# Two-layer trunk: windowed pooling mixer, then sliding-window attention with gating

A Trainium2 kernel in Tile, and a series of changes to it. Each change is traced through the code, then its result is given.

The first layer normalises 1024 tokens of width 1024, mixes them over pooling windows with gates and projects them back; the second does gated attention in which each query sees at most 128 keys and a sink. Matrix products run on TensorE, mostly with fp32 operands split into a high and a low part, three products per term, and the input projections use a Strassen-type scheme of seven block products per weight pair. Partial results go through DRAM scratch tensors such as `q_dram`, `z_dram` and `h1_dram`. Tiles share slots by tag (nine W, twelve t3 in the second layer, sixteen U, eight PSUM banks), and the framework derives the semaphore waits from the recorded reads and writes. In the last loop iteration b projects and finishes block b - 1 while it attends block b and scores block b + 1.

## The kernel

This version passes the check below. Parts that the changes do not touch are left out, as marked.

~~~python
import contextlib
from fractions import Fraction
import concourse.bass as bass
import concourse.tile as tile
from concourse import mybir
from concourse.masks import make_identity
from concourse._compat import with_exitstack
F32 = mybir.dt.float32
F32R = mybir.dt.float32r
BF16 = mybir.dt.bfloat16
I32 = mybir.dt.int32
AF = mybir.ActivationFunctionType
ALU = mybir.AluOpType
AX = mybir.AxisListType
PSUM = bass.MemoryType.PSUM
P = 128
D = 1024
S = 1024
KT = D // P
NB = S // P
HALF = 512
WINDOWS = (2, 4, 8, 16)
HD = 64
NH = 16
EPS = 1e-5
NEG = -3.0e38
INV_FREQ = (1.0, 0.1939227432012558, 0.03760603070259094, 0.007292664609849453,
            0.0014142135623842478, 0.00027424818836152554, 5.3182957344688475e-05,
            1.0313385246263351e-05)
WARM = 8
W_BUFS = 9
T3_BUFS = 14
LEAD = 3
AHEAD = 6
AHEAD1 = 9
WO_FIRST = [(0, 0), (1, 0), (0, 1), (1, 1)]
WO_PLAN = {(1, 0, 0): [(0, 2)], (1, 0, 2): [(1, 2)], (1, 0, 4): [(0, 3)], (1, 0, 6): [(1, 3)]}
STEPS = (1, 3, 4, 6)
PI_DIGITS = "3.14159265358979323846264338327950288419716939937510582097494459230781640628620899"
C_G1, C_G2, C_PS, C_W0, C_W1, C_W2, C_BZ, C_BO, C_BQ = (8 * i for i in range(9))
NCOL = 72
# ... lines 42 to 51 left out
def _sin_cos_coeffs():
    pi = Fraction(PI_DIGITS)
    s, c, fact = [], [], Fraction(1)
    for n in range(0, 16):
        if n:
            fact *= n
        t = pi ** n / fact * (-1) ** (n // 2)
        (s if n % 2 else c).append(float(t))
    return s[:7], c[:8]
@with_exitstack
def trunk(ctx, tc, x, xT, g1, pos, cols, w_in, w_pool, w_out, w_l1, b_kv, sinks, w_o, g_fin, out):
    nc = tc.nc
    mm, tr = nc.tensor.matmul, nc.tensor.transpose
    act = nc.scalar.activation
    tt, stt, ts = nc.vector.tensor_tensor, nc.vector.scalar_tensor_tensor, nc.vector.tensor_scalar
    ptt = nc.gpsimd.tensor_tensor
    const = ctx.enter_context(tc.tile_pool(name="const", bufs=1))
    h1_dram = tc.dram_tile([2, D // 32, HALF, 32], F32, name="h1_dram")
    c_dram = tc.dram_tile([AHEAD, 2, P, HALF], F32, name="c_dram")
    o_dram = tc.dram_tile([16, 2, P, HALF], F32, name="o_dram")
    c1_dram = tc.dram_tile([AHEAD1, 2, P, HALF], F32, name="c1_dram")
    q_dram = tc.dram_tile([2, HD, NH, S], F32, name="q_dram")
    z_dram = tc.dram_tile([KT, P, S], F32, name="z_dram")
    pools = {}
    turn = [0]
    def psA(name=None):
        if "l1" in pools:
            return psB()
        turn[0] += 1
        return pools["ps"].tile([P, HALF], F32, name=name or ("psA", "psD")[turn[0] % 2], bufs=2)
    def psB(dtype=F32):
        return pools["ps"].tile([P, HALF], dtype, name="psB", bufs=4)
    colt = const.tile([P, NCOL], F32, name="colt")
    ident = const.tile([P, P], F32, name="ident")
    make_identity(nc, ident)
    identr = const.tile([P, P], F32R, name="identr")
    nc.vector.tensor_copy(out=identr, in_=ident)
    ones = const.tile([P, P], F32, name="ones")
    nc.gpsimd.memset(ones, 1.0)
    onesr = const.tile([P, P], F32R, name="onesr")
    nc.vector.tensor_copy(out=onesr, in_=ones)
    warm = const.tile([P, 1], F32, name="warm")
    act(out=warm, in_=ones[:, 0:1], func=AF.Silu)
    umask = const.tile([P, 1, P], I32, name="umask")
# ... lines 96 to 98 left out
    cinv = const.tile([P, 16], F32, name="cinv")
    for i in range(16):
        nc.gpsimd.memset(cinv[:, i:i + 1], 1.0 / (i + 1))
    rcol0 = const.tile([P, NB], F32, name="rcol0")
    rcol1 = const.tile([P, NB], F32, name="rcol1")
    def col(base, i):
        return colt[:, base + i:base + i + 1]
    def rsqrt_mean(pool, out_ap, sums, n, part=None):
        v = pool.tile([P, 8], F32, name="rs_v", bufs=2)[:, :n]
        y = pool.tile([P, 8], F32, name="rs_y", bufs=2)[:, :n]
        a = pool.tile([P, 8], F32, name="rs_a", bufs=2)[:, :n]
        if n == 1:
            h = pool.tile([P, 1], F32, name="rs_h", bufs=2)
            for dst, c in ((v, 1.0), (h, -0.5)):
                ts(out=dst, in0=sums, scalar1=part, scalar2=c / D, op0=ALU.add, op1=ALU.mult)
        else:
            ts(out=v, in0=sums, scalar1=1.0 / D, scalar2=EPS, op0=ALU.mult, op1=ALU.add)
        ts(out=y.bitcast(I32), in0=v.bitcast(I32), scalar1=-0.5, scalar2=float(0x5F3759DF),
           op0=ALU.mult, op1=ALU.add)
        for it in range(3):
            z = out_ap if it == 2 else y
            if n == 1:
                ts(out=a, in0=y, scalar1=y, scalar2=h, op0=ALU.mult, op1=ALU.mult)
                ts(out=z, in0=a, scalar1=1.5, scalar2=y, op0=ALU.add, op1=ALU.mult)
            else:
                tt(out=a, in0=y, in1=y, op=ALU.mult)
                stt(out=a, in0=a, scalar=-0.5, in1=v, op0=ALU.mult, op1=ALU.mult)
                stt(out=z, in0=a, scalar=1.5, in1=y, op0=ALU.add, op1=ALU.mult)
    def diag_r(rcol, s):
        r = rcol[:, 4 * s:4 * s + 4]
        rh = const.tile([P, 4], F32R, name="rh", bufs=2)
        rl = const.tile([P, 4], F32, name="rl", bufs=2)
        nc.vector.tensor_copy(out=rh, in_=r)
        tt(out=rl, in0=r, in1=rh.bitcast(F32), op=ALU.subtract)
        dg = wp.tile([P, 2, 4, P], F32R, name="W")
        for i, v in enumerate((rh.bitcast(F32), rl)):
            tt(out=dg[:, i], in0=ident.unsqueeze(1).to_broadcast([P, 4, P]),
               in1=v.unsqueeze(2).to_broadcast([P, 4, P]), op=ALU.mult)
        return dg
    def spread_r(dg, bank):
        for i in range(2):
            mm(bank, lhsT=onesr, rhs=dg[:, i], start=(i == 0), stop=(i == 1))
        return bank
    def col_sums(acc):
        bank = psB()
        for b in range(4):
            mm(bank[:, 2 * b:2 * b + 2], lhsT=acc[:, b * P:(b + 1) * P], rhs=ones[:, 0:2],
               start=True, stop=True)
        return bank[:, 0:8].rearrange("p (b x) -> p b x", x=2)[:, :, 0]
    def split(dst_h, dst_l, src, sub=tt):
        nc.scalar.copy(out=dst_h, in_=src)
        sub(out=dst_l, in0=src, in1=dst_h.bitcast(F32), op=ALU.subtract)
    def mm3(dst, parts):
        n = len(parts)
        for i, (ah, al, bh, bl) in enumerate(parts):
            mm(dst, lhsT=ah, rhs=bh, start=(i == 0), stop=False)
            mm(dst, lhsT=ah, rhs=bl, start=False, stop=False)
            mm(dst, lhsT=al, rhs=bh, start=False, stop=(i == n - 1))
    def hs(s):
        return slice(s * HALF, (s + 1) * HALF)
    cos = const.tile([P, NB, 1, 8], F32, name="cos")
    sin = const.tile([P, NB, 1, 8], F32, name="sin")
    def rope_tables(pr):
        def rt(name, dtype=F32):
            return pr.tile([P, NB, 8], dtype, name=name)
        posi = pr.tile([P, NB], I32, name="posi")
        nc.sync.dma_start(out=posi, in_=pos)
        posf = pr.tile([P, NB, 1], F32, name="posf")
# ... lines 167 to 173 left out
        MAGIC = 1.5 * 2.0 ** 23
        tq, tr_, tf = rt("tq"), rt("tr_"), rt("tf")
        def frac(dst, src):
            ts(out=tr_, in0=src, scalar1=MAGIC, scalar2=None, op0=ALU.add)
            ts(out=tr_, in0=tr_, scalar1=-MAGIC, scalar2=None, op0=ALU.add)
            tt(out=dst, in0=src, in1=tr_, op=ALU.subtract)
# ... lines 180 to 204 left out
    sink = const.tile([P, NH], F32, name="sink")
    nsink = const.tile([P, NH], F32, name="nsink")
    bkv = const.tile([P, 256], F32, name="bkv")
    def small_loads():
        nc.sync.dma_start(out=bkv, in_=b_kv.to_broadcast([P, 256]))
        nc.sync.dma_start(out=sink, in_=sinks.to_broadcast([P, NH]))
        ts(out=nsink, in0=sink, scalar1=-1.0, scalar2=None, op0=ALU.mult)
    wp = ctx.enter_context(tc.tile_pool(name="wp", bufs=W_BUFS, side="right"))
    p0 = tc.alloc_tile_pool(name="l0", bufs=4, side="right")
    def W(shape, dtype=F32):
        return wp.tile(shape, dtype, name="W")
    def T():
        return p0.tile([P, 16 + S], F32, name="T", bufs=4)
    def t3(dtype=F32):
        return pools["t3"].tile([P, HALF], dtype, name="t3", bufs=pools.get("t3n", T3_BUFS))
    KP = [P, KT, P]
    units = [w_out[m, kh] for s in range(2) for m in range(8) for kh in range(2)]
    raws, done = [], []
    def load_to(n):
        while len(raws) < min(n, len(units)):
            raws.append(W(KP))
            nc.sync.dma_start(out=raws[-1], in_=units[len(raws) - 1])
    def split_to(n):
        load_to(n)
        while len(done) < min(n, len(units)):
            h, lo = W(KP, F32R), W(KP, F32R)
            split(h, lo, raws[len(done)])
            done.append([(h[:, k, :], lo[:, k, :]) for k in range(KT)])
    taken = [0]
    def take(ahead=1):
        i = taken[0]
        taken[0] += 1
        split_to(i + 1 + ahead)
        load_to(i + 3 + ahead)
        return done[i]
    ordered = contextlib.ExitStack()
    def order():
        ordered.enter_context(tc.manual_schedule(
            engines={mybir.EngineType.Activation, mybir.EngineType.DVE, mybir.EngineType.SP}))
    order_ = ("A11", "S2", "S1", "S3", "A12", "A22", "S4")
    class Strassen:
        def __init__(self, src, pairs, first, c_dram, bank, s1, u2, keep0):
            self.src, self.pairs, self.first, self.c_dram = src, pairs, first, c_dram
            self.bank, self.s1, self.u2, self.keep0 = bank, s1, u2, keep0
            pr = [(i, n) for j in range(0, first, 2) for n in ("A11", "A12")
                  for i in range(j, min(j + 2, first))]
            pr += [(i, n) for i in range(first) for n in order_ if n not in ("A11", "A12")]
            pr += [(i, n) for i in range(first, len(pairs)) for n in order_]
            if keep0 is False:
                for i in range(first - 1):
                    pr.remove((i, "S4"))
                    pr.insert(pr.index((i + 1, "S2")) + 1, (i, "S4"))
            self.prods, self.at = pr, {p: i for i, p in enumerate(pr)}
            self.wraw, self.wsum, self.whl, self.ops = {}, {}, {}, {}
            self.prepared, self.lead, self.made = 0, 0, {}
            self.kept, self.c_bank, self.ahead = {}, {}, {}
            self.store, self.rest, self.defer = nc.sync.dma_start, None, False
        def load_w(self, i, j):
            self.wraw[i, j] = W(KP)
            nc.sync.dma_start(out=self.wraw[i, j], in_=self.src[self.pairs[i][j]])
        def load_for(self, n):
            if n < len(self.prods):
                i, what = self.prods[n]
                if what == "A11":
                    self.load_w(i, 0)
                if i < self.first and what == "S2":
                    self.load_w(i, 0)
                    self.load_w(i, 1)
        def prepare_to(self, n):
            while self.prepared < min(n, len(self.prods)):
                at_ = self.prepared
                i, what = self.prods[at_]
                self.prepared += 1
                ahead = at_ < 2 * self.first
                wraw = self.wraw
                a11, a12 = wraw[i, 0][:, 0:4], wraw[i, 0][:, 4:8]
                if not ahead:
                    if (i, 1) not in wraw:
                        self.load_w(i, 1)
                    a21, a22 = wraw[i, 1][:, 0:4], wraw[i, 1][:, 4:8]
                if what == "S2":
                    self.wsum[i] = s1 = self.s1(i)
                    tt(out=s1, in0=a21, in1=a22, op=ALU.add)
                    tt(out=a21, in0=a11, in1=a21, op=ALU.subtract)
                    tt(out=a11, in0=s1, in1=a11, op=ALU.subtract)
                if what == "S4":
                    tt(out=a12, in0=a12, in1=a11, op=ALU.subtract)
                src = a11 if what in ("A11", "S2") else a12 if what in ("A12", "S4") else \
                    a21 if what == "S3" else a22 if what == "A22" else self.wsum[i]
                hl = W([P, 2, 4, P], F32R)
                split(hl[:, 0], hl[:, 1], src)
                self.whl[i, what] = hl
                if ahead:
                    if at_ + 2 < 2 * self.first:
                        self.load_for(at_ + 2)
                    elif at_ + 1 == 2 * self.first:
                        self.load_for(2 * self.first)
                elif i + 1 < len(self.pairs):
                    if what == "A12" or i < self.first and what == "S3":
                        self.load_w(i + 1, 0)
                    if what == "A22":
                        self.load_w(i + 1, 1)
        def product(self, dst, i, what, b, start=True):
            self.prepare_to(self.at[i, what] + 1 + self.lead)
            w, x = self.whl[i, what], self.ops[b]
            for k in range(4):
                for n, (hw, hx) in enumerate(((0, 0), (0, 1), (1, 0))):
                    mm(dst, lhsT=w[:, hw, k], rhs=x[hx][:, k], start=start and k + n == 0,
                       stop=k == 3 and n == 2, skip_group_check=not start)
        def go_ahead(self, *steps):
            for st in steps:
                i, what = self.prods[len(self.ahead)]
# ... lines 317 to 327 left out
                for f in st:
                    f()
        def pair(self, i, outs, c11, steps=((),) * 5, after=lambda: None):
            bank, product = self.bank, self.product
            def run(n):
                for f in steps[n]:
                    f()
            if i < self.first:
                p1, c = self.ahead[i, 0], self.ahead[i, 1]
                if i or not self.keep0:
                    p1, c = t3(), t3()
                    for j, t in enumerate((p1, c)):
                        nc.sync.dma_start(out=t, in_=self.ahead[i, j])
                c11(c)
            else:
                p1 = t3()
                b1 = bank()
                product(b1, i, "A11", "B11")
                nc.scalar.copy(out=p1, in_=b1)
            o12, o21, o22 = outs
            u2_ = self.u2(i)
            b2 = bank()
            product(b2, i, "S2", "T2")
            tt(out=u2_, in0=b2, in1=p1, op=ALU.add)
            self.finish_pair()
            run(0)
            b3 = bank()
            product(b3, i, "S1", "T1")
            run(1)
            b2 = bank()
            product(b2, i, "S3", "T3")
            tt(out=p1, in0=b2, in1=u2_, op=ALU.add)
            tt(out=o22, in0=b3, in1=p1, op=ALU.add)
            run(2)
            if i >= self.first:
                product(b1, i, "A12", "B21", False)
                c11(b1)
            b4 = bank()
            product(b4, i, "A22", "T4")
            tt(out=o21, in0=b4, in1=p1, op=ALU.add)
            run(3)
            def rest():
                product(b3, i, "S4", "B22", False)
                tt(out=o12, in0=b3, in1=u2_, op=ALU.add)
                run(4)
                after()
            if self.defer:
                self.rest = rest
            else:
                rest()
        def finish_pair(self):
            if self.rest:
                self.rest, f = None, self.rest
                f()
    def cast(o, src, ks):
        return [lambda k=k: nc.scalar.copy(out=o[0][:, k], in_=src[:, k]) for k in ks]
    def low(o, src, ks):
        return [lambda k=k: tt(out=o[1][:, k], in0=src[:, k], in1=o[0][:, k].bitcast(F32),
                               op=ALU.subtract) for k in ks]
    def combine(out, a, b, op, ks):
        return [lambda k=k: tt(out=out[:, k], in0=a[:, k], in1=b[:, k], op=op) for k in ks]
    HK = (slice(0, 2), slice(2, 4))
    def run(steps):
        for f in steps:
            f()
    ps0 = tc.alloc_tile_pool(name="ps0", bufs=8, space=PSUM)
    bp = tc.alloc_tile_pool(name="bp", bufs=1)
    def bank():
        return ps0.tile([P, HALF], F32, name="b")
    U, Z, CH, BZ = ({} for _ in range(4))
    pairs = []
    def add(d, i, m0, m1):
        d[i] = len(pairs)
        pairs.append((m0, m1))
# ... lines 402 to 410 left out
    st0 = Strassen(w_in, pairs, AHEAD, c_dram, bank,
                   lambda i: pools["t3"].tile([P, 4, P], F32, name="S1", bufs=2) if i else
# ... lines 413 to 415 left out
    for n in ("T1", "B22", "B21", "T3", "T2", "B11"):
        ops[n] = tuple([bp.tile([P, 4, HALF], F32R, name=f"{n}{'hl'[i]}") for i in range(2)])
    yp = tc.alloc_tile_pool(name="yp", bufs=1)
    xp = tc.alloc_tile_pool(name="xp", bufs=1, side="right")
    Y = {n: yp.tile([P, 4, HALF], F32, name=f"y{n}") for n in ("11", "21", "12", "22")}
    wu = const.tile([P, 128], F32, name="wu")
    nc.vector.memset(wu, 0.0)
    wu = wu.bitcast(BF16)
    def warm_up(n):
        wb = bank()
        for _ in range(n):
            mm(wb[:, 0:256], lhsT=wu[:, 0:P], rhs=wu, start=True, stop=True)
    order()
    ss = const.tile([P, NB], F32, name="ss0")
    xb = {}
    gB = W([P, D])
    def load_x(b):
        xb[b] = T()[:, 0:D] if b < 4 else xp.tile([P, D], F32, name=f"x{b}")
        nc.sync.dma_start(out=xb[b], in_=x[b * P:(b + 1) * P, :])
    def square(b):
        act(out=W([P, D], BF16), in_=xb[b], func=AF.Square, accum_out=ss[:, b:b + 1])
    def normed(b):
        stt(out=xb[b], in0=xb[b], scalar=rcol0[:, b:b + 1], in1=gB, op0=ALU.mult, op1=ALU.mult)
# ... lines 439 to 482 left out
    tp = tc.alloc_tile_pool(name="tp", bufs=1, side="right", reuse_waits="tile")
    ops["T4"] = tuple([tp.tile([P, 4, HALF], F32R, name=f"T4{'hl'[i]}") for i in range(2)])
# ... lines 485 to 495 left out
    pools["t3"] = tc.alloc_tile_pool(name="bt", bufs=1, reuse_waits="tile")
    st0.lead = LEAD
    spilled, last = [], []
    def spill(f, s, t):
        spilled.append(nc.sync.dma_start(out=o_dram[f, s], in_=t))
# ... lines 501 to 526 left out
    def half(t, s):
        return t[:, 16 + s * HALF:16 + (s + 1) * HALF]
    def silu_(dst, src):
        act(out=dst, in_=src, func=AF.Silu)
    def z_pair(i):
        o = [[t3(), t3()], [t3(), t3()]]
        pair(i, (o[0][1], o[1][0], o[1][1]), lambda b1: silu_(o[0][0], b1))
        for d in range(2):
            for s in range(2):
                if d or s:
                    silu_(o[d][s], o[d][s])
        return o
# ... lines 539 to 590 left out
    def gated(g, src):
        pl = [parts(t) for t in src]
        mix(g, z_pair(Z[g]), pl)
    for g in range(4):
# ... lines 595 to 600 left out
        if g == 0:
            gated(g, src)
            with tc.tile_pool(name="rope", bufs=1) as pr, tc.issue_after(spilled[-1].ins):
# ... lines 604 to 610 left out
    big = ctx.enter_context(tc.tile_pool(name="big", bufs=16, reuse_waits="tile"))
    ps = tc.alloc_tile_pool(name="ps", bufs=4, space=PSUM, reuse_waits="tile")
    pools["ps"] = ps
    def U2(dtype=F32R):
        return big.tile([P, 2, HALF], dtype, name="U")
    late = []
    r0 = tc.alloc_tile_pool(name="r0", bufs=16, reuse_waits="tile")
# ... lines 618 to 631 left out
    for f in range(15):
        raw0[f] = r0.tile([P, HALF], F32, name="r")
# ... lines 634 to 640 left out
    yp = tc.alloc_tile_pool(name="y1", bufs=1, reuse_waits="tile")
    Y = {n: yp.tile([P, 4, HALF], F32, name=f"y{n}") for n in ("11", "21", "12", "22")}
    misc = tc.alloc_tile_pool(name="misc", bufs=1, side="right", reuse_waits="tile")
    bq_ = tc.alloc_tile_pool(name="b1", bufs=1, reuse_waits="tile")
    ops1 = {n: tuple([bq_.tile([P, 4, HALF], F32R, name=f"{n}{'hl'[i]}") for i in range(2)])
            for n in ("B11", "B21")}
    def t2():
        return misc.tile([P, HALF], F32, name="t2", bufs=4)
    def T2():
        return misc.tile([P, HALF], F32, name="T", bufs=4)
    def raw1(f):
        t = misc.tile([P, HALF], F32, name="raw", bufs=6)
        nc.sync.dma_start(out=t, in_=o_dram[f, 1])
        return t
    def put_aside(s, m, h1):
        hT = T2()
        nc.vector.transpose(out=hT, in_=h1.rearrange("p (r j) -> p j r", j=16))
        nc.sync.dma_start(
            out=h1_dram[s, 4 * m:4 * m + 4].rearrange("i (r j) c -> (i r) (j c)", j=16), in_=hT)
    rrow = [None, None]
    def stats1(s, acc):
        rsqrt_mean(const, rcol1[:, 4 * s:4 * s + 4], col_sums(acc), 4)
        rrow[s] = diag_r(rcol1, s)
    def spread1(s):
        dg, rrow[s] = rrow[s], misc.tile([P, HALF], F32, name="rrow", bufs=1)
        nc.scalar.copy(out=rrow[s], in_=spread_r(dg, psB()))
    def normed1(s, y):
        rb = rrow[s].unsqueeze(1).to_broadcast([P, 2, HALF])
        return [lambda k=k: tt(out=y[:, k], in0=y[:, k], in1=rb, op=ALU.mult) for k in HK]
    acc = None
    for s in range(2):
        for m in range(8):
            xin = T2()
            nc.sync.dma_start(out=xin, in_=xT[m * P:(m + 1) * P, hs(s)])
            if s == m == 0:
                sp_order.close()
            dst = psA()
            for kh in range(2):
                w = take()
                for k in range(KT):
                    f = 8 * kh + k
                    mm(dst, lhsT=w[k][0], rhs=oHL[f][0], start=(f == 0), stop=False)
                    mm(dst, lhsT=w[k][0], rhs=oHL[f][1], start=False, stop=False)
                    mm(dst, lhsT=w[k][1], rhs=oHL[f][0], start=False, stop=(f == 15))
            if s == 1:
                y, o = (Y["11"], ops1["B11"]) if m < 4 else (Y["21"], ops1["B21"])
                if m == 0:
                    stats1(0, acc)
                elif m == 1:
                    spread1(0)
                elif m in (2, 5):
                    run(normed1(0, y))
                elif m in (3, 6):
                    run(cast(o, y, HK) + low(o, y, HK))
            if s == 0 and m == 7:
                oHL = operands(1, raw1)
            h1 = t2()
            tt(out=h1, in0=dst, in1=xin, op=ALU.add)
            act(out=Y[f"{m // 4 + 1}{s + 1}"][:, m % 4], in_=h1, func=AF.Copy, scale=col(C_G2, m))
            hb = t2()
            act(out=hb, in_=h1, func=AF.Identity, bias=col(C_BO, m))
            if m == 0:
                acc = misc.tile([P, HALF], F32, name="acc", bufs=2)
                act(out=acc, in_=h1, func=AF.Square)
            else:
                act(out=xin, in_=h1, func=AF.Square)
                tt(out=acc, in0=acc, in1=xin, op=ALU.add)
            put_aside(s, m, hb)
    st1 = Strassen(w_l1, [(8, 9)] + [(2 * i, 2 * i + 1) for i in (0, 1, 2, 3, 5, 6, 7, 8)],
                   AHEAD1, c1_dram, lambda: pools["ps"].tile([P, HALF], F32, name="b"),
                   lambda i: keep.tile([P, 4, P], F32, name="S1", bufs=1), lambda i: t3(), False)
    st1.ops.update(ops1)
    st1.load_for(0)
    st1.load_for(1)
    st1.prepare_to(2)
    ps.release()
    pools["ps"] = ps = tc.alloc_tile_pool(name="ps1", bufs=4, space=PSUM, reuse_waits="tile")
    pools["l1"] = True
    y11, y12, y21, y22 = Y["11"], Y["12"], Y["21"], Y["22"]
    class Tiles:
        def __init__(self):
            self.t = [U2(), U2()]
        def __getitem__(self, ix):
            k = ix[1]
            return self.t[k.start // 2] if isinstance(k, slice) else self.t[k // 2][:, k % 2]
    o1 = st1.ops
    st1.store = nc.scalar.dma_start
    st1.go_ahead([], [lambda: stats1(1, acc)], [lambda: spread1(1)],
                 [lambda: run(normed1(1, y22) + normed1(1, y12))])
    misc.release()
    keep = ctx.enter_context(tc.tile_pool(name="keep", bufs=1, side="right", reuse_waits="tile"))
    kT = keep.tile([P, 4, S], F32R, name="kT")
    vtok = keep.tile([P, NB, P], F32, name="vtok")
    neg = keep.tile([P, 1], F32, name="neg")
    nc.gpsimd.memset(neg, NEG)
    tp = tc.alloc_tile_pool(name="tp1", bufs=1, side="right", reuse_waits="tile")
    for n in ("T2", "T1", "T3", "T4"):
        o1[n] = (Tiles(), Tiles())
    o1["B22"] = tuple([tp.tile([P, 4, HALF], F32R, name=f"B22{'hl'[i]}") for i in range(2)])
    st1.go_ahead(combine(y12, y22, y12, ALU.subtract, HK),
                 cast(o1["T3"], y12, HK) + combine(y11, y12, y11, ALU.add, HK),
                 cast(o1["T2"], y11, HK) + low(o1["T3"], y12, HK),
# ... lines 743 to 749 left out
    pools["t3"] = ctx.enter_context(tc.tile_pool(name="t3b", bufs=1, reuse_waits="tile"))
    pools["t3n"] = 12
    st1.lead = LEAD
    p1_ = tc.alloc_tile_pool(name="l1", bufs=2, reuse_waits="tile")
# ... lines 754 to 757 left out
    def rotary(x, n, b):
# ... lines 759 to 761 left out
        t = [p1_.tile([P, n, 8], F32, name=f"rot{i}", bufs=2) for i in range(4)]
# ... lines 763 to 769 left out
    def kv(b):
# ... lines 771 to 774 left out
        kk = p1_.tile([P, 2, 1, HD], F32, name="kk")
# ... lines 776 to 778 left out
        kh = p1_.tile([P, 2, 2, HD], F32R, name="kh", bufs=3)
        kl = p1_.tile([P, 2, 2, HD], F32R, name="kl", bufs=3)
# ... lines 781 to 793 left out
    for i, src in enumerate((cos, sin)):
        ex = p1_.tile([P, NB, 8, NH], F32, name="ex")
        nc.gpsimd.tensor_copy(out=ex, in_=src.rearrange("p b o i -> p (b o) i").unsqueeze(3)
                              .to_broadcast([P, NB, 8, NH]))
        tab = p1_.tile([P, S], F32, name=f"tab{i}", bufs=1)
        for s in range(2):
# ... lines 800 to 803 left out
            nc.scalar.copy(out=tab[:, hs(s)], in_=bk)
        tabs.append(tab)
    kv_steps = [lambda: kv(0), lambda: kv(1)]
    for b in range(NB):
        if b + 2 < NB:
            kv_steps.append(lambda b=b: kv(b + 2))
        kv_steps.append(lambda b=b: transpose_k(b))
    def between(n=5):
        return [[kv_steps.pop(0)] if kv_steps else [] for _ in range(n)]
    def q_store(t, s, x, biased):
        hi, lo = t3(F32R), t3()
        if biased:
            nc.scalar.copy(out=hi, in_=x)
            tt(out=lo, in0=x, in1=hi.bitcast(F32), op=ALU.subtract)
        else:
            act(out=hi, in_=x, func=AF.Identity, bias=col(C_BQ, t))
            stt(out=lo, in0=x, scalar=col(C_BQ, t), in1=hi.bitcast(F32), op0=ALU.add,
                op1=ALU.subtract)
        for j, o in enumerate((hi.bitcast(F32), lo)):
            (nc.sync if j else nc.scalar).dma_start(out=q_dram[j, 8 * t:8 * t + 8, :, hs(s)].rearrange(
                "i h c -> (i h) c"), in_=o)
    def turn_pair(s, x1, x2):
        c, sn = tabs[0][:, hs(s)], tabs[1][:, hs(s)]
        a, b, d = t3(), t3(), t3()
        stt(out=a, in0=x1, scalar=col(C_BQ, 0), in1=c, op0=ALU.add, op1=ALU.mult)
        stt(out=b, in0=x2, scalar=col(C_BQ, 1), in1=sn, op0=ALU.add, op1=ALU.mult)
        stt(out=d, in0=x2, scalar=col(C_BQ, 1), in1=c, op0=ALU.add, op1=ALU.mult)
        stt(out=x1, in0=x1, scalar=col(C_BQ, 0), in1=sn, op0=ALU.add, op1=ALU.mult)
        tt(out=a, in0=a, in1=b, op=ALU.subtract)
        tt(out=d, in0=d, in1=x1, op=ALU.add)
        q_store(0, s, a, True)
        q_store(1, s, d, True)
    def q_pair(i):
        o = {n: t3() for n in ((0, 1), (1, 0), (1, 1))}
        def done(s):
            if i:
                for j in range(2):
                    q_store(2 * i + j, s, o[j, s], False)
            else:
                kv_steps.insert(2 + 4 * s, lambda: turn_pair(s, o[0, s], o[1, s]))
        steps = between()
        steps[3].append(lambda: done(0))
        st1.pair(1 + i, [o[0, 1], o[1, 0], o[1, 1]], lambda c: o.setdefault((0, 0), c), steps,
                 lambda: done(1))
    for i in range(4):
        q_pair(i)
    for f in kv_steps:
        f()
    p1_.release()
    pe = ctx.enter_context(tc.tile_pool(name="pe", bufs=2, reuse_waits="tile"))
    woH, woL = [None] * 16, [None] * 16
    wo_raw = {}
    def fetch_wo(n, k2):
        wo_raw[n, k2] = W([P, 2, HALF])
        nc.sync.dma_start(out=wo_raw[n, k2], in_=w_o[n, k2])
    def load_wo(n, k2):
        if (n, k2) not in wo_raw:
            fetch_wo(n, k2)
        raw = wo_raw[n, k2]
        h, lo = U2(), U2()
        split(h, lo, raw)
        for i in range(2):
            woH[8 * n + 2 * k2 + i], woL[8 * n + 2 * k2 + i] = h[:, i], lo[:, i]
    def t4(dtype=F32):
        return t3(dtype).rearrange("p (h c) -> p h c", c=P)
    qraw = {}
    def load_q(b, js):
        if (b, js) not in qraw and b < NB:
            qraw[b, js] = [t4(), t4()]
            for g, raw in enumerate(qraw[b, js]):
                h = 8 * g + 4 * js
                nc.sync.dma_start(out=raw, in_=q_dram[:, :, h:h + 4, b * P:(b + 1) * P].rearrange(
                    "a d h c -> (a d) h c"))
    def queries(b, js):
        load_q(b, js)
        res = []
        for raw in qraw.pop((b, js)):
            t = pe.tile([P, HALF], F32R, name="qT", bufs=4)
            nc.scalar.copy(out=t, in_=raw.rearrange("p h c -> p (h c)"))
            res.append(t)
        load_q(*((b, 1) if js == 0 else (b + 1, 0)))
        return res
    pts = {}
    def scores(b, js, qT):
        cols_ = slice(8 * js, 8 * js + 8)
        smax = pe.tile([P, 8], F32, name="smax")
        den = pe.tile([P, 8], F32, name="den")
        res = [pe.tile([P, 4, P], F32, name=f"pt{js}", bufs=2) for _ in range(2)]
        um = umask.to_broadcast([P, 2, P])
        def pair(g, i2):
            bank = psB()
            bv = bank.rearrange("p (h c) -> p h c", c=256)
            at = 4 * g + 2 * i2
            for i in range(2):
                lq = qT[g][:, (2 * i2 + i) * P:(2 * i2 + i + 1) * P]
                lo, dst = (0, bv[:, i, P:256]) if b == 0 else ((b - 1) * P, bv[:, i, :])
                mm(dst, lhsT=lq, rhs=kT[:, 2 * g, lo:(b + 1) * P], start=True, stop=False)
                mm(dst, lhsT=lq, rhs=kT[:, 2 * g + 1, lo:(b + 1) * P], start=False, stop=True)
            if b == 0:
                nc.vector.copy_predicated(out=bv[:, :, P:256], mask=um,
                                          data=neg.unsqueeze(1).to_broadcast([P, 2, P]))
            else:
                nc.vector.copy_predicated(out=bv[:, :, P:256], mask=um, data=bv[:, :, 0:P])
            m = smax[:, at:at + 2]
            nc.vector.tensor_reduce(out=m, in_=bv[:, :, P:256], axis=AX.X, op=ALU.max)
            for i in range(2):
                h = 8 * js + at + i
                ts(out=m[:, i:i + 1], in0=m[:, i:i + 1], scalar1=-0.125, scalar2=nsink[:, h:h + 1],
                   op0=ALU.mult, op1=ALU.min)
                act(
                    out=res[g][:, 2 * i2 + i, :], in_=bv[:, i, P:256], func=AF.Exp, scale=0.125,
                    bias=smax[:, at + i:at + i + 1], accum_out=den[:, at + i:at + i + 1])
        def norm():
            es = pe.tile([P, 8], F32, name="es")
            tt(out=es, in0=sink[:, cols_], in1=smax, op=ALU.add)
            act(out=es, in_=es, func=AF.Exp)
            tt(out=es, in0=den, in1=es, op=ALU.add)
            nc.vector.reciprocal(out=es, in_=es)
            for g in range(2):
                ptt(out=res[g], in0=res[g],
                    in1=es[:, 4 * g:4 * g + 4].unsqueeze(2).to_broadcast([P, 4, P]), op=ALU.mult)
        def last():
            pair(1, 1)
            norm()
        return res, [lambda: pair(0, 0), lambda: pair(0, 1), lambda: pair(1, 0), last]
    z_out = []
    def gates():
        for at_, s_, c in z_out:
            act(out=c, in_=c, func=AF.Silu, bias=col(C_BZ, at_))
        for at_, s_, c in z_out:
            nc.scalar.dma_start(out=z_dram[at_, :, hs(s_)], in_=c)
        z_out.clear()
    def z_pair(i, steps, then=lambda: None):
        o = {n: t3() for n in ((0, 1), (1, 0), (1, 1))}
        def most():
            z_out.extend((2 * i + j, s_, o[j, s_]) for j, s_ in ((0, 0), (1, 1), (1, 0)))
            gates()
            then()
        steps[3].append(most)
        st1.pair(5 + i, [o[0, 1], o[1, 0], o[1, 1]], lambda c: o.setdefault((0, 0), c), steps,
                 lambda: z_out.append((2 * i, 1, o[0, 1])))
    vp = {}
    vals = [[[pe.tile([P, 3, HD], F32R, name=f"v{n}{i}{j}", bufs=1) for n in "hl"]
             for j in range(3 - i)] for i in range(2)]
    for pair_ in vals[0] + vals[1]:
        for t in pair_:
            ts(out=t[:, 1], in0=ident[:, 0:HD], scalar1=0.0, scalar2=None, op0=ALU.mult)
    def values(b):
        for i in range(2 if b else 1):
            v = vtok[:, b, :]
            if i:
                v = pe.tile([P, P], F32, name="vd", bufs=1)
                ptt(out=v, in0=vtok[:, b, :], in1=vtok[:, b - 1, :], op=ALU.subtract)
            vp[b, i] = vals[i][b % (3 - i)]
            h, lo = (t[:, 0::2, :] for t in vp[b, i])
            split(h, lo, v.rearrange("p (g d) -> p g d", d=HD))
    zts = {}
    def load_z(b, js):
        if b < NB:
            zts[b, js] = zt = pe.tile([P, 4, P], F32, name="zt", bufs=2)
            nc.sync.dma_start(out=zt, in_=z_dram[4 * js:4 * js + 4, :, b * P:(b + 1) * P]
                              .rearrange("m p c -> p m c"))
    def probs(b, js):
        terms = []
        for g in range(2):
            bank = psB()
            for i in range(4):
                tr(bank[:, i * P:(i + 1) * P], pts[b, js][g][:, i, :], ident)
            h, lo = t4(F32R), t4(F32R)
            split(h, lo, bank.rearrange("p (h c) -> p h c", c=P))
            terms.append((vp[max(b - 1, 0), 0], g, h, lo))
            if b:
                own = t4(F32R), t4(F32R)
                for a, t in zip(own, (h, lo)):
                    nc.gpsimd.affine_select(out=a, in_=t.bitcast(F32), pattern=[[0, 4], [1, P]],
                                            compare_op=ALU.is_ge, fill=0.0, base=0,
                                            channel_multiplier=-1)
                terms.append((vp[b, 1], g, *own))
        return terms
    def attend(b, js, terms):
        bank = psA("psA")
        for g in range(2):
            ops = [(v[n][:, g:g + 2].rearrange("p a d -> p (a d)"), p)
                   for v, gg, h, lo in terms if gg == g
                   for n, p in ((0, h), (1, h), (0, lo))]
            for i, (v, p) in enumerate(ops):
                mm(bank, lhsT=v, rhs=p, start=(g == i == 0), stop=(g == 1 and i == len(ops) - 1))
        at = t4()
        tt(out=at, in0=bank.rearrange("p (j c) -> p j c", c=P), in1=zts.pop((b, js)), op=ALU.mult)
        if b or js:
            load_z(*((b, 1) if js == 0 else (b + 1, 0)))
        aH = pe.tile([P, 4, P], F32R, name="aH", bufs=3)
        aL = pe.tile([P, 4, P], F32R, name="aL", bufs=3)
        split(aH, aL, at)
        return aH, aL
    def weights_at(*at):
        for n, k2 in WO_PLAN.get(at, ()):
            load_wo(n, k2)
    def project(b, js, a, dst, parts, between, summed):
        for i in range(len(parts) * 4):
            n, c = parts[i // 4]
            kk = i % 4
            k = 4 * js + kk
            if i in STEPS and between:
                between.pop(0)()
            weights_at(b, js, i)
            o = dst[i // 4]
            mm(o, lhsT=a[0][:, kk, :], rhs=woH[8 * n + k][:, c], start=(k == 0), stop=False)
            mm(o, lhsT=a[0][:, kk, :], rhs=woL[8 * n + k][:, c], start=False, stop=False)
            mm(o, lhsT=a[1][:, kk, :], rhs=woH[8 * n + k][:, c], start=False, stop=(k == KT - 1))
            if js and kk == 3:
                summed(i // 4, slice(n * HALF + c.start, n * HALF + c.stop))
    def finish(b, h2, ss):
        r = pe.tile([P, 1], F32, name="rfin")
        if b == NB - 1:
# ... lines 1019 to 1021 left out
            for n in (1, 0):
                nc.sync.dma_start(out=out[b * P:(b + 1) * P, hs(n)], in_=h2[:, hs(n)])
            return
        rsqrt_mean(const, r, ss[:, 1:2], 1, ss[:, 0:1])
        act(out=h2, in_=h2, func=AF.Copy, scale=r)
        nc.scalar.dma_start(out=out[b * P:(b + 1) * P, :], in_=h2)
    halves = [(0, slice(0, HALF)), (1, slice(0, HALF))]
    thirds = [(0, slice(0, HALF)), (1, slice(0, 256)), (1, slice(256, HALF))]
    prev, terms = [], {}
    z_pair(0, [[] for _ in range(5)])
    steps = [[]]
    for js in range(2):
        pts[0, js], fs = scores(0, js, queries(0, js))
        steps += [[f] for f in fs]
    values(0)
    z_pair(1, [steps[0], steps[1] + steps[5], steps[2] + steps[6], steps[3] + steps[7],
               steps[4] + steps[8]])
    for js in range(2):
        qT = queries(1, js)
        terms = {}
        pts[1, js], fs = scores(1, js, qT)
        steps = [[f] for f in fs] + [[lambda js=js, t=terms: prev.append(attend(0, js, t[0]))]]
        steps[0 if js else 2].append(lambda js=js, t=terms: t.setdefault(0, probs(0, js)))
        if js:
            for i, a_ in enumerate(WO_FIRST):
                steps[min(2 + i // 2, 4)].append(lambda a_=a_: fetch_wo(*a_))
        z_pair(2 + js, steps, lambda js=js: load_z(0, js))
    st1.finish_pair()
    gates()
    tp.release()
    ps.release()
    pools["ps"] = ctx.enter_context(tc.tile_pool(name="ps2", bufs=4, space=PSUM,
                                                 reuse_waits="tile"))
    del pools["l1"]
    end = ctx.enter_context(tc.tile_pool(name="end", bufs=1, side="right", reuse_waits="tile"))
    gfin = end.tile([P, D], F32, name="gfin")
    nc.sync.dma_start(out=gfin, in_=g_fin.to_broadcast([P, D]))
    for n, k2 in WO_FIRST:
        load_wo(n, k2)
    for b in range(1, NB + 1):
        last = b == NB
        if not last:
            values(b)
        a, dst = [], []
        def summed(i, c):
            junk = dst[i]
            tt(out=h2[:, c], in0=dst[i], in1=h2[:, c], op=ALU.add)
            act(out=junk, in_=h2[:, c], func=AF.Square, accum_out=ss[:, i:i + 1])
            if i == 0:
                ts(out=ss[:, 0:1], in0=ss[:, 0:1], scalar1=D * EPS, scalar2=None, op0=ALU.add)
            ptt(out=h2[:, c], in0=h2[:, c], in1=gfin[:, c], op=ALU.mult)
            if last and i == 1:
                tt(out=ss[:, 0:1], in0=ss[:, 0:1], in1=ss[:, 1:2], op=ALU.add)
        for js in range(2):
            steps = []
            if js == 0:
                h2 = W([P, D])
                sb, bb = divmod(b - 1, 4)
                nc.sync.dma_start(
                    out=h2.rearrange("p (f c) -> p f c", c=32),
                    in_=h1_dram[sb, :, bb * P:(bb + 1) * P, :].rearrange("f p c -> p f c"))
                ss = pe.tile([P, 3], F32, name="ss")
            if b + 1 < NB:
                qT = queries(b + 1, js)
            if not last:
                terms = probs(b, js)
            if b + 1 < NB:
                pts[b + 1, js], steps = scores(b + 1, js, qT)
            if js == 0:
                dst = [psA("psD") for _ in range(2)]
                if last:
                    dst = [dst[0], dst[1][:, 0:256], psB()[:, 0:256]]
            project(b, js, prev[js], dst, thirds if last else halves, steps, summed)
            for f in steps:
                f()
            if not last:
                a.append(attend(b, js, terms))
        finish(b - 1, h2, ss)
        prev = a
def tile_trunk(tc, *args):
    with tc.manual_schedule(engines={mybir.EngineType.PE}):
        trunk(tc, *args)
def kernel(**inputs):
# ... lines 1105 to 1109 left out
    def stationary(w):
        k, n = w.shape
        return f(w.reshape(k // P, P, n // P, P).transpose(2, 1, 0, 3))
    def cols(v):
        return v.reshape(-1, P).T
# ... lines 1115 to 1139 left out
    args = [nc.dram_tensor(k, v.shape, mybir.dt.from_np(v.dtype), kind="ExternalInput").ap()
            for k, v in arrays.items()]
    o = nc.dram_tensor("out", (S, D), F32, kind="ExternalOutput").ap()
# ... lines 1143 to 1147 left out
~~~

## The check

Each version is built for the chip and then run in the instruction-level simulator with its race detector on. The run must end, and the outputs must be finite and agree with the reference within bounds. A version can fail by a data race (a PSUM bank conflict among them), a semaphore race, a deadlock, NaN or inf, wrong values, a read of memory that it has not written, or a refusal by the build. The simulator fills memory that was never written with NaN and refuses most reads of bytes that still belong to an earlier tile. Tile gives a tile its slot at its first write; tiles of one tag take their slots in the order in which the code first writes them, while other ready work may be reordered; a deadlock over slots is found when the kernel is built.

## Change 1, to the kernel above

~~~diff
--- before.py
+++ after.py
@@ -76,7 +76,7 @@
     turn = [0]
     def psA(name=None):
         if "l1" in pools:
-            return psB()
+            return pools["ps"].tile([P, HALF], F32, name=pools["l1"], bufs=4)
         turn[0] += 1
         return pools["ps"].tile([P, HALF], F32, name=name or ("psA", "psD")[turn[0] % 2], bufs=2)
     def psB(dtype=F32):
@@ -677,11 +677,12 @@
             dst = psA()
             for kh in range(2):
                 w = take()
-                for k in range(KT):
+                ks = [(k, n) for k in range(KT) for n in range(3)] if s or m or kh else \
+                    [(k, n) for k in range(KT) for n in (0, 2)] + [(k, 1) for k in range(KT)]
+                for k, n in ks:
                     f = 8 * kh + k
-                    mm(dst, lhsT=w[k][0], rhs=oHL[f][0], start=(f == 0), stop=False)
-                    mm(dst, lhsT=w[k][0], rhs=oHL[f][1], start=False, stop=False)
-                    mm(dst, lhsT=w[k][1], rhs=oHL[f][0], start=False, stop=(f == 15))
+                    mm(dst, lhsT=w[k][int(n == 2)], rhs=oHL[f][int(n == 1)],
+                       start=(f == n == 0), stop=(f == 15 and n == 2))
             if s == 1:
                 y, o = (Y["11"], ops1["B11"]) if m < 4 else (Y["21"], ops1["B21"])
                 if m == 0:
@@ -714,8 +715,9 @@
     st1.load_for(1)
     st1.prepare_to(2)
     ps.release()
-    pools["ps"] = ps = tc.alloc_tile_pool(name="ps1", bufs=4, space=PSUM, reuse_waits="tile")
-    pools["l1"] = True
+    pools["ps"] = ctx.enter_context(tc.tile_pool(name="ps1", bufs=4, space=PSUM,
+                                                 reuse_waits="tile"))
+    pools["l1"] = "psB"
     y11, y12, y21, y22 = Y["11"], Y["12"], Y["21"], Y["22"]
     class Tiles:
         def __init__(self):
@@ -824,15 +826,13 @@
                 "i h c -> (i h) c"), in_=o)
     def turn_pair(s, x1, x2):
         c, sn = tabs[0][:, hs(s)], tabs[1][:, hs(s)]
-        a, b, d = t3(), t3(), t3()
-        stt(out=a, in0=x1, scalar=col(C_BQ, 0), in1=c, op0=ALU.add, op1=ALU.mult)
-        stt(out=b, in0=x2, scalar=col(C_BQ, 1), in1=sn, op0=ALU.add, op1=ALU.mult)
-        stt(out=d, in0=x2, scalar=col(C_BQ, 1), in1=c, op0=ALU.add, op1=ALU.mult)
-        stt(out=x1, in0=x1, scalar=col(C_BQ, 0), in1=sn, op0=ALU.add, op1=ALU.mult)
-        tt(out=a, in0=a, in1=b, op=ALU.subtract)
-        tt(out=d, in0=d, in1=x1, op=ALU.add)
-        q_store(0, s, a, True)
-        q_store(1, s, d, True)
+        def step(t, f1, f2, op):
+            a, b = t3(), t3()
+            stt(out=a, in0=x1, scalar=col(C_BQ, 0), in1=f1, op0=ALU.add, op1=ALU.mult)
+            stt(out=b, in0=x2, scalar=col(C_BQ, 1), in1=f2, op0=ALU.add, op1=ALU.mult)
+            tt(out=a, in0=a, in1=b, op=op)
+            q_store(t, s, a, True)
+        return [lambda: step(0, c, sn, ALU.subtract), lambda: step(1, sn, c, ALU.add)]
     def q_pair(i):
         o = {n: t3() for n in ((0, 1), (1, 0), (1, 1))}
         def done(s):
@@ -866,7 +866,7 @@
             woH[8 * n + 2 * k2 + i], woL[8 * n + 2 * k2 + i] = h[:, i], lo[:, i]
     def t4(dtype=F32):
         return t3(dtype).rearrange("p (h c) -> p h c", c=P)
-    qraw = {}
+    qraw, early = {}, {}
     def load_q(b, js):
         if (b, js) not in qraw and b < NB:
             qraw[b, js] = [t4(), t4()]
@@ -875,6 +875,8 @@
                 nc.sync.dma_start(out=raw, in_=q_dram[:, :, h:h + 4, b * P:(b + 1) * P].rearrange(
                     "a d h c -> (a d) h c"))
     def queries(b, js):
+        if (b, js) in early:
+            return early.pop((b, js))
         load_q(b, js)
         res = []
         for raw in qraw.pop((b, js)):
@@ -957,11 +959,11 @@
             vp[b, i] = vals[i][b % (3 - i)]
             h, lo = (t[:, 0::2, :] for t in vp[b, i])
             split(h, lo, v.rearrange("p (g d) -> p g d", d=HD))
-    zts = {}
+    zts, z_loads = {}, {}
     def load_z(b, js):
         if b < NB:
             zts[b, js] = zt = pe.tile([P, 4, P], F32, name="zt", bufs=2)
-            nc.sync.dma_start(out=zt, in_=z_dram[4 * js:4 * js + 4, :, b * P:(b + 1) * P]
+            z_loads[b, js] = nc.sync.dma_start(out=zt, in_=z_dram[4 * js:4 * js + 4, :, b * P:(b + 1) * P]
                               .rearrange("m p c -> p m c"))
     def probs(b, js):
         terms = []
@@ -1043,21 +1045,18 @@
         steps = [[f] for f in fs] + [[lambda js=js, t=terms: prev.append(attend(0, js, t[0]))]]
         steps[0 if js else 2].append(lambda js=js, t=terms: t.setdefault(0, probs(0, js)))
         if js:
-            for i, a_ in enumerate(WO_FIRST):
-                steps[min(2 + i // 2, 4)].append(lambda a_=a_: fetch_wo(*a_))
+            for at_, f, i in ((0, fetch_wo, 0), (1, fetch_wo, 1), (1, fetch_wo, 2),
+                              (2, fetch_wo, 3), (2, load_wo, 0), (3, load_wo, 1),
+                              (3, load_wo, 2), (4, load_wo, 3)):
+                steps[at_].append(lambda f=f, i=i: f(*WO_FIRST[i]))
+            steps[2].append(lambda: early.update({(2, 0): queries(2, 0)}))
         z_pair(2 + js, steps, lambda js=js: load_z(0, js))
     st1.finish_pair()
     gates()
     tp.release()
-    ps.release()
-    pools["ps"] = ctx.enter_context(tc.tile_pool(name="ps2", bufs=4, space=PSUM,
-                                                 reuse_waits="tile"))
-    del pools["l1"]
+    pools["l1"] = "b"
     end = ctx.enter_context(tc.tile_pool(name="end", bufs=1, side="right", reuse_waits="tile"))
     gfin = end.tile([P, D], F32, name="gfin")
-    nc.sync.dma_start(out=gfin, in_=g_fin.to_broadcast([P, D]))
-    for n, k2 in WO_FIRST:
-        load_wo(n, k2)
     for b in range(1, NB + 1):
         last = b == NB
         if not last:
@@ -1077,9 +1076,12 @@
             if js == 0:
                 h2 = W([P, D])
                 sb, bb = divmod(b - 1, 4)
-                nc.sync.dma_start(
-                    out=h2.rearrange("p (f c) -> p f c", c=32),
-                    in_=h1_dram[sb, :, bb * P:(bb + 1) * P, :].rearrange("f p c -> p f c"))
+                with tc.issue_after(z_loads[b % NB, b // NB].ins):
+                    nc.sync.dma_start(
+                        out=h2.rearrange("p (f c) -> p f c", c=32),
+                        in_=h1_dram[sb, :, bb * P:(bb + 1) * P, :].rearrange("f p c -> p f c"))
+                    if b == 1:
+                        nc.sync.dma_start(out=gfin, in_=g_fin.to_broadcast([P, D]))
                 ss = pe.tile([P, 3], F32, name="ss")
             if b + 1 < NB:
                 qT = queries(b + 1, js)
~~~

The change reorders the first matmuls, keeps the ps1 PSUM pool to the end, moves queries, load_wo and the gfin and h2 loads, and splits turn_pair into two returned closures. Two things are to be checked: whether the closures turn_pair returns are run, so that q_dram is fully written before load_q reads it, and whether the early queries(2, 0) finds free t3 and qT slots.

`done` still holds `kv_steps.insert(2 + 4 * s, lambda: turn_pair(s, o[0, s], o[1, s]))`, and each entry of `kv_steps` is executed by a bare `f()` that ignores the return value. `turn_pair` now only binds `c, sn`, defines `step` and returns two lambdas, so the list is dropped and `step` is never entered. The other `q_store` call stands under `if i:` with `2 * i + j`, which gives t = 2 to 7. `q_store` writes `8 * t:8 * t + 8`, so rows 0 to 15 of the 64 in `q_dram` get no store, high and low part alike. `load_q` reads all 64 rows, first for (0, 0).

The early call adds no fault. `queries(1, 1)` has already issued the raw loads of (2, 0); the copies free those two t3 slots for `load_q(2, 1)`, and the qT pair of (1, 0) was read in the third z_pair. The unwritten rows are met well before that: `queries(0, 0)` copies them into qT, and every score of block 0 contracts over them.

Verdict: it produces NaN or inf.

Result: the version produced NaN or inf.

~~~text
NonfiniteError: q_dram_66 has 16384 nan elements, 25%
~~~

## Change 2, to the kernel above

~~~diff
--- before.py
+++ after.py
@@ -1043,8 +1043,10 @@
         steps = [[f] for f in fs] + [[lambda js=js, t=terms: prev.append(attend(0, js, t[0]))]]
         steps[0 if js else 2].append(lambda js=js, t=terms: t.setdefault(0, probs(0, js)))
         if js:
-            for i, a_ in enumerate(WO_FIRST):
-                steps[min(2 + i // 2, 4)].append(lambda a_=a_: fetch_wo(*a_))
+            for at_, f, i in ((0, fetch_wo, 0), (1, fetch_wo, 1), (1, fetch_wo, 2),
+                              (2, fetch_wo, 3), (2, load_wo, 0), (3, load_wo, 1),
+                              (3, load_wo, 2), (4, load_wo, 3)):
+                steps[at_].append(lambda f=f, i=i: f(*WO_FIRST[i]))
         z_pair(2 + js, steps, lambda js=js: load_z(0, js))
     st1.finish_pair()
     gates()
@@ -1056,8 +1058,6 @@
     end = ctx.enter_context(tc.tile_pool(name="end", bufs=1, side="right", reuse_waits="tile"))
     gfin = end.tile([P, D], F32, name="gfin")
     nc.sync.dma_start(out=gfin, in_=g_fin.to_broadcast([P, D]))
-    for n, k2 in WO_FIRST:
-        load_wo(n, k2)
     for b in range(1, NB + 1):
         last = b == NB
         if not last:
~~~

The change moves the four WO_FIRST load_wo calls from after st1's last pair into that pair's steps, and issues their fetch_wo loads earlier. Two things are to be checked: whether the U slots that load_wo writes are free of T1 to T4 operands still to be read, and whether the nine W slots hold the fetched tiles beside the pair's raw and split weights without a circular wait.

The four names T2, T1, T3 and T4 hold two `Tiles()` of two `U2()` each, which fills all 16 U slots. In pair 8, the last one, T2 is read before run(0), T1 before run(1), T3 before run(2) and T4 before run(3). `load_wo` takes `h, lo = U2(), U2()`, first in run(2), and four calls take eight slots. Twelve slots have had their last read before run(2), so no pending operand is displaced. `st1.finish_pair()` precedes the loop, so `woH` is set for k 0 to 3 when `project` first reads it.

From raw (8, 0) on, W tiles are written in this order: raw (8, 0), the split of (7, A22), raw (8, 1), the splits of (8, S2), (7, S4), (8, S1), (8, S3) and (8, A22), the first fetch, the split of (8, S4), then three fetches. That is thirteen for nine slots. Before run(1) the products have read the first four splits, the A22 split has read raw (8, 1), and the S4 split has read raw (8, 0). The S4 split can have the slot of (7, A22), read in pair 7, and the last three fetches wait only on readers traced before them, so no circle can form.

Verdict: it passes the check.

Result: the version passed the check.

## Change 3, to the kernel above

~~~diff
--- before.py
+++ after.py
@@ -933,12 +933,11 @@
         for at_, s_, c in z_out:
             nc.scalar.dma_start(out=z_dram[at_, :, hs(s_)], in_=c)
         z_out.clear()
-    def z_pair(i, steps, then=lambda: None):
+    def z_pair(i, steps):
         o = {n: t3() for n in ((0, 1), (1, 0), (1, 1))}
         def most():
             z_out.extend((2 * i + j, s_, o[j, s_]) for j, s_ in ((0, 0), (1, 1), (1, 0)))
             gates()
-            then()
         steps[3].append(most)
         st1.pair(5 + i, [o[0, 1], o[1, 0], o[1, 1]], lambda c: o.setdefault((0, 0), c), steps,
                  lambda: z_out.append((2 * i, 1, o[0, 1])))
@@ -990,8 +989,7 @@
                 mm(bank, lhsT=v, rhs=p, start=(g == i == 0), stop=(g == 1 and i == len(ops) - 1))
         at = t4()
         tt(out=at, in0=bank.rearrange("p (j c) -> p j c", c=P), in1=zts.pop((b, js)), op=ALU.mult)
-        if b or js:
-            load_z(*((b, 1) if js == 0 else (b + 1, 0)))
+        load_z(*((b, 1) if js == 0 else (b + 1, 0)))
         aH = pe.tile([P, 4, P], F32R, name="aH", bufs=3)
         aL = pe.tile([P, 4, P], F32R, name="aL", bufs=3)
         split(aH, aL, at)
@@ -1042,10 +1040,12 @@
         pts[1, js], fs = scores(1, js, qT)
         steps = [[f] for f in fs] + [[lambda js=js, t=terms: prev.append(attend(0, js, t[0]))]]
         steps[0 if js else 2].append(lambda js=js, t=terms: t.setdefault(0, probs(0, js)))
+        if js == 0:
+            load_z(0, 0)
         if js:
             for i, a_ in enumerate(WO_FIRST):
                 steps[min(2 + i // 2, 4)].append(lambda a_=a_: fetch_wo(*a_))
-        z_pair(2 + js, steps, lambda js=js: load_z(0, js))
+        z_pair(2 + js, steps)
     st1.finish_pair()
     gates()
     tp.release()
~~~

The change drops z_pair's then callback, issues load_z(0, 0) before the third z_pair call, and lets every attend call issue the next load_z. Two things are to be checked: whether every z_dram plane that load_z(0, 0) reads is stored by gates before it, and whether every plane that load_z(0, 1) reads is stored before attend(0, 0) issues it.

`most` runs in step 3 of each z_pair and has `gates()` store planes `2 * i` and `2 * i + 1` for s = 0. `load_z(0, 0)` reads `z_dram[0:4]`, columns 0 to 127, which lie in half 0. Planes 0 and 1 are stored in `z_pair(0)`, planes 2 and 3 in `z_pair(1)`, and both calls precede the new load. This place holds.

`attend(0, 0)` is entry 4 of the steps given to `z_pair` with i = 2. Without the test `if b or js:` it now issues `load_z(0, 1)`, which reads planes 4 to 7. Planes 4 and 5 are stored in step 3 of that same pair. Half 0 of planes 6 and 7 is stored only by `most` in step 3 of the z_pair with i = 3. Step 4 of the earlier pair runs at its end or, when `rest` is deferred, in the next pair's `self.finish_pair()`, which stands before run(0). In both cases planes 6 and 7 have no store yet, so the read has no writer to wait for. Half of zt is never-written memory, and `attend(0, 1)` multiplies its bank by it.

Verdict: it produces NaN or inf.

Result: the version produced NaN or inf.

~~~text
NonfiniteError: z_dram_67 has 32768 nan elements, 50%
~~~

## Change 4, on top of change 2

~~~diff
--- before.py
+++ after.py
@@ -957,11 +957,11 @@
             vp[b, i] = vals[i][b % (3 - i)]
             h, lo = (t[:, 0::2, :] for t in vp[b, i])
             split(h, lo, v.rearrange("p (g d) -> p g d", d=HD))
-    zts = {}
+    zts, z_loads = {}, {}
     def load_z(b, js):
         if b < NB:
             zts[b, js] = zt = pe.tile([P, 4, P], F32, name="zt", bufs=2)
-            nc.sync.dma_start(out=zt, in_=z_dram[4 * js:4 * js + 4, :, b * P:(b + 1) * P]
+            z_loads[b, js] = nc.sync.dma_start(out=zt, in_=z_dram[4 * js:4 * js + 4, :, b * P:(b + 1) * P]
                               .rearrange("m p c -> p m c"))
     def probs(b, js):
         terms = []
@@ -1057,7 +1057,6 @@
     del pools["l1"]
     end = ctx.enter_context(tc.tile_pool(name="end", bufs=1, side="right", reuse_waits="tile"))
     gfin = end.tile([P, D], F32, name="gfin")
-    nc.sync.dma_start(out=gfin, in_=g_fin.to_broadcast([P, D]))
     for b in range(1, NB + 1):
         last = b == NB
         if not last:
@@ -1077,9 +1076,12 @@
             if js == 0:
                 h2 = W([P, D])
                 sb, bb = divmod(b - 1, 4)
-                nc.sync.dma_start(
-                    out=h2.rearrange("p (f c) -> p f c", c=32),
-                    in_=h1_dram[sb, :, bb * P:(bb + 1) * P, :].rearrange("f p c -> p f c"))
+                with tc.issue_after(z_loads[b % NB, b // NB].ins):
+                    nc.sync.dma_start(
+                        out=h2.rearrange("p (f c) -> p f c", c=32),
+                        in_=h1_dram[sb, :, bb * P:(bb + 1) * P, :].rearrange("f p c -> p f c"))
+                    if b == 1:
+                        nc.sync.dma_start(out=gfin, in_=g_fin.to_broadcast([P, D]))
                 ss = pe.tile([P, 3], F32, name="ss")
             if b + 1 < NB:
                 qT = queries(b + 1, js)
~~~

The change records each load_z DMA in z_loads and places each h2 load, and the gfin load in the first iteration, behind one of them through issue_after. Two things are to be checked: whether z_loads[b % NB, b // NB] names an already issued DMA for every b and adds no circular wait, and whether gfin is written before the first ptt in summed reads it.

For b = 1 to 7 the key is (b, 0), and for b = 8 it is (0, 1). `attend(b - 1, 1)` calls `load_z(b, 0)`: for b = 1 that is step 4 of the last z_pair, finished by `st1.finish_pair()`, and for later b it is traced in iteration b - 1. (0, 1) was issued through `then` in the last z_pair. The key (8, 0), which `if b < NB` never creates, is not asked for. The z load waits for one of two zt slots, and (b, 0) can take that of (b - 1, 0), already read by `attend(b - 1, 0)`. Nothing in it needs h2 or gfin, and both loads are on `nc.sync`, so the added edge only follows code order.

The gfin load is traced under `if js == 0:` and `if b == 1:`. `summed` is called under `if js and kk == 3`, so its first `ptt` with `gfin[:, c]` belongs to js = 1 of that iteration and waits on the load as a recorded read after write. The gfin bytes follow `tp.release()`; the B22 products that read there were traced by `finish_pair`. gfin is written once and stays.

Verdict: it passes the check.

Result: the version passed the check.

## Change 5, on top of change 4

~~~diff
--- before.py
+++ after.py
@@ -76,7 +76,7 @@
     turn = [0]
     def psA(name=None):
         if "l1" in pools:
-            return psB()
+            return pools["ps"].tile([P, HALF], F32, name=pools["l1"], bufs=4)
         turn[0] += 1
         return pools["ps"].tile([P, HALF], F32, name=name or ("psA", "psD")[turn[0] % 2], bufs=2)
     def psB(dtype=F32):
@@ -714,8 +714,9 @@
     st1.load_for(1)
     st1.prepare_to(2)
     ps.release()
-    pools["ps"] = ps = tc.alloc_tile_pool(name="ps1", bufs=4, space=PSUM, reuse_waits="tile")
-    pools["l1"] = True
+    pools["ps"] = ctx.enter_context(tc.tile_pool(name="ps1", bufs=4, space=PSUM,
+                                                 reuse_waits="tile"))
+    pools["l1"] = "psB"
     y11, y12, y21, y22 = Y["11"], Y["12"], Y["21"], Y["22"]
     class Tiles:
         def __init__(self):
@@ -1051,10 +1052,7 @@
     st1.finish_pair()
     gates()
     tp.release()
-    ps.release()
-    pools["ps"] = ctx.enter_context(tc.tile_pool(name="ps2", bufs=4, space=PSUM,
-                                                 reuse_waits="tile"))
-    del pools["l1"]
+    pools["l1"] = "b"
     end = ctx.enter_context(tc.tile_pool(name="end", bufs=1, side="right", reuse_waits="tile"))
     gfin = end.tile([P, D], F32, name="gfin")
     for b in range(1, NB + 1):
~~~

The change keeps the ps1 PSUM pool to the end instead of replacing it with ps2, and makes psA take its tag from pools["l1"], first psB and then b. Two things are to be checked: whether four b slots suffice for the dst tiles and attend banks live together, and whether the b banks of st1's last pair are released before psA reuses them.

In an iteration b below 8 the tag b is first written by dst[0] and dst[1] in `project(b, 0, ...)`, then by the banks of `attend(b, 0, ...)` and `attend(b, 1, ...)`: four tiles for four slots. The attend bank ends with the `tt` into `at`; dst ends with the `act` into `junk`, traced in `project(b, 1, ...)` before the second attend. At most three are live together. The third dst of the last iteration is a psB tile, when no scores are made. Four b and four psB fill the eight banks that the Trainium skill's page "PSUM — Partial Sum Buffer" gives, and by that page a `start` clears bits only in its own bank, so an attend leaves the open dst sums alone.

Pair 8 is below `first`, so it makes four b tiles: S2, S1, S3 and A22. Their readers are the `tt` calls into `u2_`, `p1`, `o22` and `o21`, and the S1 bank is read last for `o12` in `rest`. `st1.finish_pair()` traces that before `pools["l1"] = "b"`. A dst write waits for these readers, and `start=(k == 0)` overwrites what they leave.

Verdict: it passes the check.

Result: the version passed the check.

## Change 6, on top of change 4

~~~diff
--- before.py
+++ after.py
@@ -76,7 +76,7 @@
     turn = [0]
     def psA(name=None):
         if "l1" in pools:
-            return psB()
+            return pools["ps"].tile([P, HALF], F32, name=pools["l1"], bufs=4)
         turn[0] += 1
         return pools["ps"].tile([P, HALF], F32, name=name or ("psA", "psD")[turn[0] % 2], bufs=2)
     def psB(dtype=F32):
@@ -714,8 +714,9 @@
     st1.load_for(1)
     st1.prepare_to(2)
     ps.release()
-    pools["ps"] = ps = tc.alloc_tile_pool(name="ps1", bufs=4, space=PSUM, reuse_waits="tile")
-    pools["l1"] = True
+    pools["ps"] = ctx.enter_context(tc.tile_pool(name="ps1", bufs=4, space=PSUM,
+                                                 reuse_waits="tile"))
+    pools["l1"] = "psB"
     y11, y12, y21, y22 = Y["11"], Y["12"], Y["21"], Y["22"]
     class Tiles:
         def __init__(self):
@@ -866,7 +867,7 @@
             woH[8 * n + 2 * k2 + i], woL[8 * n + 2 * k2 + i] = h[:, i], lo[:, i]
     def t4(dtype=F32):
         return t3(dtype).rearrange("p (h c) -> p h c", c=P)
-    qraw = {}
+    qraw, early = {}, {}
     def load_q(b, js):
         if (b, js) not in qraw and b < NB:
             qraw[b, js] = [t4(), t4()]
@@ -875,6 +876,8 @@
                 nc.sync.dma_start(out=raw, in_=q_dram[:, :, h:h + 4, b * P:(b + 1) * P].rearrange(
                     "a d h c -> (a d) h c"))
     def queries(b, js):
+        if (b, js) in early:
+            return early.pop((b, js))
         load_q(b, js)
         res = []
         for raw in qraw.pop((b, js)):
@@ -1047,14 +1050,12 @@
                               (2, fetch_wo, 3), (2, load_wo, 0), (3, load_wo, 1),
                               (3, load_wo, 2), (4, load_wo, 3)):
                 steps[at_].append(lambda f=f, i=i: f(*WO_FIRST[i]))
+            steps[2].append(lambda: early.update({(2, 0): queries(2, 0)}))
         z_pair(2 + js, steps, lambda js=js: load_z(0, js))
     st1.finish_pair()
     gates()
     tp.release()
-    ps.release()
-    pools["ps"] = ctx.enter_context(tc.tile_pool(name="ps2", bufs=4, space=PSUM,
-                                                 reuse_waits="tile"))
-    del pools["l1"]
+    pools["l1"] = "b"
     end = ctx.enter_context(tc.tile_pool(name="end", bufs=1, side="right", reuse_waits="tile"))
     gfin = end.tile([P, D], F32, name="gfin")
     for b in range(1, NB + 1):
~~~

The change keeps the ps1 PSUM pool to the end with psA on tag b, and runs queries(2, 0) inside the last z_pair, keeping its result in early. Two things are to be checked: whether the qT and t3 slots taken by queries(2, 0) and its following load_q come free without a circular wait, and whether four b slots suffice for the dst tiles and attend banks live together.

`queries(1, 1)` already issued `load_q(2, 0)`, so the early call in step 2 of pair 8 copies two raw t3 tiles into qT and then runs `load_q(2, 1)`. The four qT slots hold the pairs of (1, 0) and (1, 1); the first was read in steps 0 to 3 of the preceding z_pair, so two are free. For t3 the others live are the previous pair's `o[0, 1]`, `p1`, `c`, `u2_`, four tiles of `probs(0, 1)` and `o22`, nine in all. With two raw tiles that is eleven, and `o21` makes twelve of twelve. The new raws may have to wait for the old ones, whose copies are traced just before, so the wait points back. In the loop `early.pop` hands the pair out once.

Each iteration but the last first writes four tiles of tag b: two dst in `project(b, 0, ...)` and one bank in each attend. The dst tiles end in `summed` of `project(b, 1, ...)`, before the second attend bank is written, and the first bank ends at its `tt` into `at`. Three are live at most, and the extra dst of the last iteration is psB.

Verdict: it passes the check.

Result: the version passed the check.

## Change 7, on top of change 4

~~~diff
--- before.py
+++ after.py
@@ -76,7 +76,7 @@
     turn = [0]
     def psA(name=None):
         if "l1" in pools:
-            return psB()
+            return pools["ps"].tile([P, HALF], F32, name=pools["l1"], bufs=4)
         turn[0] += 1
         return pools["ps"].tile([P, HALF], F32, name=name or ("psA", "psD")[turn[0] % 2], bufs=2)
     def psB(dtype=F32):
@@ -677,11 +677,12 @@
             dst = psA()
             for kh in range(2):
                 w = take()
-                for k in range(KT):
+                ks = [(k, n) for k in range(KT) for n in range(3)] if s or m or kh else \
+                    [(k, n) for k in range(KT) for n in (0, 2)] + [(k, 1) for k in range(KT)]
+                for k, n in ks:
                     f = 8 * kh + k
-                    mm(dst, lhsT=w[k][0], rhs=oHL[f][0], start=(f == 0), stop=False)
-                    mm(dst, lhsT=w[k][0], rhs=oHL[f][1], start=False, stop=False)
-                    mm(dst, lhsT=w[k][1], rhs=oHL[f][0], start=False, stop=(f == 15))
+                    mm(dst, lhsT=w[k][int(n == 2)], rhs=oHL[f][int(n == 1)],
+                       start=(f == n == 0), stop=(f == 15 and n == 2))
             if s == 1:
                 y, o = (Y["11"], ops1["B11"]) if m < 4 else (Y["21"], ops1["B21"])
                 if m == 0:
@@ -714,8 +715,9 @@
     st1.load_for(1)
     st1.prepare_to(2)
     ps.release()
-    pools["ps"] = ps = tc.alloc_tile_pool(name="ps1", bufs=4, space=PSUM, reuse_waits="tile")
-    pools["l1"] = True
+    pools["ps"] = ctx.enter_context(tc.tile_pool(name="ps1", bufs=4, space=PSUM,
+                                                 reuse_waits="tile"))
+    pools["l1"] = "psB"
     y11, y12, y21, y22 = Y["11"], Y["12"], Y["21"], Y["22"]
     class Tiles:
         def __init__(self):
@@ -866,7 +868,7 @@
             woH[8 * n + 2 * k2 + i], woL[8 * n + 2 * k2 + i] = h[:, i], lo[:, i]
     def t4(dtype=F32):
         return t3(dtype).rearrange("p (h c) -> p h c", c=P)
-    qraw = {}
+    qraw, early = {}, {}
     def load_q(b, js):
         if (b, js) not in qraw and b < NB:
             qraw[b, js] = [t4(), t4()]
@@ -875,6 +877,8 @@
                 nc.sync.dma_start(out=raw, in_=q_dram[:, :, h:h + 4, b * P:(b + 1) * P].rearrange(
                     "a d h c -> (a d) h c"))
     def queries(b, js):
+        if (b, js) in early:
+            return early.pop((b, js))
         load_q(b, js)
         res = []
         for raw in qraw.pop((b, js)):
@@ -1047,14 +1051,12 @@
                               (2, fetch_wo, 3), (2, load_wo, 0), (3, load_wo, 1),
                               (3, load_wo, 2), (4, load_wo, 3)):
                 steps[at_].append(lambda f=f, i=i: f(*WO_FIRST[i]))
+            steps[2].append(lambda: early.update({(2, 0): queries(2, 0)}))
         z_pair(2 + js, steps, lambda js=js: load_z(0, js))
     st1.finish_pair()
     gates()
     tp.release()
-    ps.release()
-    pools["ps"] = ctx.enter_context(tc.tile_pool(name="ps2", bufs=4, space=PSUM,
-                                                 reuse_waits="tile"))
-    del pools["l1"]
+    pools["l1"] = "b"
     end = ctx.enter_context(tc.tile_pool(name="end", bufs=1, side="right", reuse_waits="tile"))
     gfin = end.tile([P, D], F32, name="gfin")
     for b in range(1, NB + 1):
~~~

The change reorders the first group's matmuls, keeps the ps1 PSUM pool to the end with psA on tag b, and runs queries(2, 0) inside the last z_pair. Two things are to be checked: whether each dst sum still has every product once, with start only on its first matmul, and whether the early queries(2, 0) and its load_q find qT and t3 slots without a circular wait.

For s = m = kh = 0 the list `ks` is eight pairs of n = 0 and 2, then eight of n = 1: 24 entries, as in the plain order. `w[k][int(n == 2)]` and `oHL[f][int(n == 1)]` give high by high for n = 0, high by low for n = 1, low by high for n = 2. Every dst thus gets 48 distinct products. `start=(f == n == 0)` is true only for f = 0 and n = 0, which stands first in either list; `stop` falls on f = 15, n = 2, last of the plain order that kh = 1 always takes.

The early call copies raws that `queries(1, 1)` already loaded. Its two qT slots come from (1, 0), whose scores ran in steps 0 to 3 of the preceding z_pair. In t3 stand the previous `o[0, 1]`, `p1`, `c`, `u2_`, four `probs(0, 1)` tiles, `o22` and two raws: eleven, and `o21` is the twelfth of twelve. Where the raws of `load_q(2, 1)` lack a slot they wait for copies traced directly before, so no wait points forward. psA's four b slots hold at most two dst and two attend banks per iteration.

Verdict: it passes the check.

Result: the version passed the check.
